# A change to a kernel

A Trainium2 kernel in raw Bass. Each change is traced through the code before it is run; then its result is given, and at the end why.

## The inputs

From the reference program:

~~~python
D_MODEL = 1024
BATCH = 1
SEQ = 128
DEPTH = 2
DEC_BATCH = 1
DEC_SEQ = 256
PAST_LEN = 128
GRID_W = 64
N_MIXERS = 2
N_MLSTM_LAYERS = (DEPTH + 1) // 2
N_ATTN_LAYERS = DEPTH // 2
EPS = 1e-6
M_HEADS = 4
M_DQK = D_MODEL // (2 * M_HEADS)
M_DV = D_MODEL // M_HEADS
M_CHUNK = 128
M_CONV_W = 3
M_QK_DIM = 2 * M_HEADS * M_DQK
M_V_DIM = M_HEADS * M_DV
M_IN_DIM = M_QK_DIM + M_V_DIM + M_V_DIM + 4 * M_HEADS
M_F_BIAS_LO = 3.0
M_F_BIAS_HI = 6.0
A_HEADS = 16
A_KV_HEADS = 4
A_HEAD_DIM = D_MODEL // A_HEADS
A_ROPE_AXIS = A_HEAD_DIM // 2
ROPE_THETA = 10000.0
Q_BLOCK = 128
A_QKV_DIM = (A_HEADS + 2 * A_KV_HEADS) * A_HEAD_DIM
P_HEADS = 8
P_NKEYS = 128
P_NEXPERTS = P_NKEYS * P_NKEYS
P_DKEY = 256
P_TOPK = 16
P_TOKEN_BLOCK = 128
kernel_name = 'hybrid_mlstm_gqa_peer_diffusion_step'
~~~

The reference program's inputs, by name, type and shape:

~~~text
x_prompt: float32 [1, 128, 1024]
x_sample: float32 [1, 256, 1024]
state_mlstm_C: float32 [1, 1, 2, 4, 128, 256]
state_mlstm_n: float32 [1, 1, 2, 4, 128]
state_mlstm_m: float32 [1, 1, 2, 4]
cache_attn_k: float32 [1, 1, 4, 128, 64]
cache_attn_v: float32 [1, 1, 4, 128, 64]
c: float32 [1, 1024]
c_ctx: float32 [1024]
ada_w: float32 [2, 1024, 6144]
ada_b: float32 [2, 6144]
norm_g: float32 [2, 2, 1024]
final_g: float32 [1024]
mlstm_w_in: float32 [1, 1024, 3088]
mlstm_conv_w: float32 [1, 3, 1024]
mlstm_conv_b: float32 [1, 1024]
mlstm_gate_b: float32 [1, 16]
mlstm_head_g: float32 [1, 1024]
mlstm_w_out: float32 [1, 1024, 1024]
attn_w_qkv: float32 [1, 1024, 1536]
attn_q_g: float32 [1, 64]
attn_k_g: float32 [1, 64]
attn_w_out: float32 [1, 1024, 1024]
peer_w_q: float32 [2, 1024, 2048]
peer_subkeys: float32 [2, 8, 2, 128, 128]
peer_u: float32 [2, 16384, 1024]
peer_v: float32 [2, 16384, 1024]
~~~

## The kernel

This version passes the check below. Parts that the changes do not touch are left out, as marked.

~~~python
import concourse.bass as bass
from concourse import mybir
from contextlib import ExitStack
import numpy as np
F32 = mybir.dt.float32
U32 = mybir.dt.uint32
ALU = mybir.AluOpType
ACT = mybir.ActivationFunctionType
AX = mybir.AxisListType
P = 128
D = 1024
KC = D // P
EPS = 1e-6
DEPTH = 2
MH, DQK, DV = 4, 128, 256
KSCALE = DQK ** -0.5
AH, AKV, HD = 16, 4, 64
ASCALE = HD ** -0.5
QKV = (AH + 2 * AKV) * HD
PH, NKEYS, TOPK = 8, 128, 16
# ... lines 21 to 23 left out
GS = 2
GROUPS = SLOTS // GS
QUARTERS = 4
QH = PH // QUARTERS
RING = 6
AHEAD = 7
WC = 256
WRING = 3
# ... lines 32 to 39 left out
BLOCKS = {"P": [0], "S": [1, 2]}
# ... lines 41 to 49 left out
def plan():
    def norm(l, w, g):
        for b in BLOCKS[g]:
            yield ("NORM", l, w, b)
            yield ("NT", l, w, b)
    def mlstm(g):
        nb = len(BLOCKS[g])
        yield from norm(0, 0, g)
        yield from (("MLQK", g, h) for h in range(2))
        for h in range(2):
# ... lines 60 to 73 stand in the diff
        nb = len(BLOCKS[g])
        yield from norm(1, 0, g)
# ... lines 76 to 78 left out
        yield from ((k, g, b, kv) for b in range(nb) for kv in range(AKV) for k in ("AS", "AP", "AV"))
        yield ("T2", 1, g)
        yield from (("OUT", 1, g, h) for h in range(2))
    def choice(l, g, b, quarters, queries):
        for q in quarters:
            if queries:
                yield ("PQ", l, g, q)
            yield from ((k, l, g, b, q) for k in ("PS", "PT", "PC", "PG"))
# ... lines 87 to 93 stand in the diff
        done = spent = 0
        chosen = QUARTERS - sum(s[0] == "PG" and (s[1], BLOCKS[s[2]][s[3]]) == (l, b) for s in steps)
        for s in steps:
            upto = min(int((GROUPS - 4) * spent / total), chosen * GROUPS // QUARTERS - AHEAD * (chosen < QUARTERS))
            if upto > done:
                yield ("GROUPS", l, b, done, upto)
                done = upto
            yield s
            spent += cost(s)
            chosen += s[0] == "PG" and (s[1], BLOCKS[s[2]][s[3]]) == (l, b)
# ... lines 104 to 119 stand in the diff
        if q == 2:
            yield from ((k, 0, "P", 0, 0) for k in ("PT", "PC", "PG"))
    first, others, every = range(1), range(1, QUARTERS), range(QUARTERS)
    later = list(mlstm("S"))
# ... lines 124 to 132 stand in the diff
    yield from spread(1, 1, [*choice(1, "S", 0, others, True), *choice(1, "S", 1, range(2), False), ("FG",), ("YOUT", 0)])
    yield from spread(1, 2, [*choice(1, "S", 1, range(2, QUARTERS), False), ("YOUT", 1)])
    yield ("YOUT", 2)
PLAN = list(plan())
# ... lines 137 to 143 stand in the diff
            order += [i + 1, i]
            i += 2
# ... lines 146 to 154 left out
def psum_tiles(s):
    k = s[0]
    nb = len(BLOCKS[s[1]]) if len(s) > 1 and s[1] in ("P", "S") else 0
    if k == "MOD":
        return "AADADADD"
    if k == "NT":
        return "AD"
    if k == "MLQK":
# ... lines 163 to 178 stand in the diff
        return "A" * (2 * len(BLOCKS[s[2]]) + 2)
    if k == "OUT":
        return "D" * (2 * len(BLOCKS[s[2]]))
    if k == "PQ":
        return "AAAA"
    if k == "PS":
        return "D" if s[4] else "DAA"
    if k == "AT":
        return "AAA"
    if k == "AS":
        return "AAAA"
    if k == "AP":
        return "DDDD"
    if k == "AV":
        return "D"
    if k in ("GATE", "FG"):
        return "AA"
    return ""
# ... lines 197 to 219 left out
def weight_loads(A):
    loads, turns, free_at, tiles = [], {}, {}, 0
    last_early = PLAN.index(("PS", 0, "P", 0, QUARTERS - 1))
    for i, s in enumerate(PLAN):
        for src, last in weight_tiles(s, A):
            n = len(loads)
            place = n % (WRING + RING * GS) if i <= last_early else n % WRING
            turns[place] = turns.get(place, 0) + 1
            loads.append((src, place, turns[place], free_at.get(place, 0)))
            free_at[place] = tiles + last + 1
# ... lines 230 to 239 stand in the diff
    def after(*kinds):
# ... lines 241 to 253 stand in the diff
    if s[0] == "AS" and who == "P":
# ... lines 255 to 264 left out
def trunk(nc, A, O):
    ctx = ExitStack()
    with ctx:
        def sb(name, shape, dt=F32):
            return ctx.enter_context(nc.sbuf_tensor(name, shape, dt))
        def sem(name):
            return ctx.enter_context(nc.semaphore(name))
# ... lines 272 to 274 left out
        xb = sb("xb", [P, 2, D])
        hT = sb("hT", [P, KC, 2 * P])
        small = sb("small", [P, NSMALL])
        diag = sb("diag", [P, RING * GS, P])
# ... lines 279 to 284 left out
        side = sb("side", [P, D])
# ... lines 286 to 290 left out
        arena = sb("arena", [P, ARENA])
# ... lines 292 to 294 left out
        ident, ones = cst("ident"), cst("ones")
        tri = cst("tri").rearrange("p (d n) -> p d n", d=2)
        mask = cst("mask").rearrange("p (d n) -> p d n", d=2)
# ... lines 298 to 313 left out
        raw, _ = area(at, KC, 2 * P + 2)
        hm, _ = area(at, 2, D)
        at += KC * (2 * P + 2)
        cv, at = area(at, KC, 2 * P)
        va, at = area(at, 2, MH, DV + 1)
        Cst, at = area(at, MH, DV + 1)
        W = xn[:, 0:512].rearrange("p (h n) -> p h n", n=P)
        WT = xn[:, 512:1024].rearrange("p (h n) -> p h n", n=P)
        Nn = sb("Nn", [P, MH, DV + 1])
        Nflat = Nn[:].rearrange("p a b -> p (a b)")
# ... lines 324 to 348 left out
        ig = cols(80, 16).rearrange("p (b d h) -> p b d h", b=2, d=2)
        nlf = cols(96, 16).rearrange("p (b d h) -> p b d h", b=2, d=2)
        bt = cols(112, 32).rearrange("p (b n) -> p b n", b=2)
        rcol = cols(144, 16).rearrange("p (b d h) -> p b d h", b=2, d=2)
        mst = cols(160, 8).rearrange("p (d h) -> p d h", d=2)
        rall, rmx, nMp = cols(168, 4), cols(172, 4), cols(176, 4)
        t12, ae = cols(180, 8), cols(188, 8)
# ... lines 356 to 361 stand in the diff
        gates_all = gtmp[:, 0].rearrange("p (b n) -> p b n", b=2)
        acc = ctx.enter_context(nc.psum_tensor("acc", [P, D], F32))
        banks = [ctx.enter_context(nc.psum_tensor(f"bank{i}", [P, 512], F32)) for i in range(BANKS)]
        inputs_in = sem("inputs_in")
        w_in = [sem(f"weights_in{i}") for i in range(WRING + RING * GS)]
        loads, last_use = weight_loads(A)
        rows_in = [sem(f"rows_in{i}") for i in range(RING * GS)]
        tile_full = sem("tile_full")
        act_freed, dve_freed = sem("act_emptied_tile"), sem("dve_emptied_tile")
        freed = {"A": act_freed, "D": dve_freed}
        act_step, dve_step = sem("act_step"), sem("dve_step")
        act_chain, dve_chain = sem("act_chain"), sem("dve_chain")
        zeroed = sem("zeroed")
# ... lines 375 to 380 stand in the diff
        dots, gelus, weighted, diags, summed = sem("dots"), sem("gelus"), sem("weighted"), sem("diags"), sem("summed")
        side_summed, side_zero = sem("side_summed"), sem("side_zero")
        sum_read, y_done, stored = sem("sum_read"), sem("y_done"), sem("stored")
# ... lines 384 to 394 stand in the diff
                total["acts"] += s[0] in ACT_ENDS
                total["dves"] += dve_ends(s)
            def begin(i):
# ... lines 398 to 407 stand in the diff
                return place["first"] + j + 1
            def by(j):
                return freed[owner[place["first"] + j][0]]
            def emptied(j):
                return owner[place["first"] + j][1]
            def next_of(sem, k=1):
                key = id(sem)
                seen[key] = seen.get(key, 0) + k
                return seen[key]
            def one():
                place["chain"] += 1
# ... lines 419 to 425 stand in the diff
            return slice(b * P, (b + 1) * P)
# ... lines 427 to 449 left out
        block = ctx.enter_context(nc.Block())
# ... lines 451 to 459 stand in the diff
        @block.gpsimd
        def _(pool):
            for n, (l, b) in enumerate(GORDER):
                for g in range(n * GROUPS, (n + 1) * GROUPS):
# ... lines 464 to 469 left out
                    for j in range(GS):
                        r = (g % RING) * GS + j
                        slot = (g - n * GROUPS) * GS + j
                        if g < RING:
                            pool.wait_ge(tile_full, last_use[WRING + r])
                        nc.gpsimd.indirect_dma_start(
                            out=rows[:, r, :], out_offset=None, in_=A["uv"],
                            in_offset=bass.IndirectOffsetOnAxis(ap=eidx[:, b, slot:slot + 1], axis=0))\
# ... lines 478 to 484 stand in the diff
                    pe.wait_ge(by(j - BANKS), emptied(j - BANKS))
                return tile(j)
            def mm(out, lhsT, rhs, start, stop):
                return nc.tensor.matmul(out, lhsT, rhs, start=start, stop=stop)
            def weights():
                _, place, turn, _ = loads[used[0]]
# ... lines 491 to 497 left out
            def transposes(out, ins):
                for i, a in enumerate(ins):
                    last = nc.tensor.transpose(out[:, i * P:(i + 1) * P], a, ident)
                return last
# ... lines 502 to 529 left out
            def group(order, n, slot, ring, turn, g):
                if g == 2 and n >= GROUPS:
                    pe.wait_ge(sum_read, n // GROUPS)
                if g is None or g >= 2:
                    add_up(order, n - 2, (ring - 2) % RING, g == 2)
# ... lines 535 to 541 stand in the diff
                tiles, by_act, by_dve, acts, dves = begin(n_entry)
                if by_act:
                    pe.wait_ge(act_freed, by_act)
# ... lines 545 to 578 left out
                elif k == "MLG":
                    nb = len(BLOCKS[s[1]])
                    t = open_tile(0)
# ... lines 582 to 589 stand in the diff
                        last = mm(t[:, b * 16 + 8:b * 16 + 16], ones, nlf[:, b].rearrange("p d h -> p (d h)"), True, True)
                    last.then_inc(tile_full, 1)
                elif k == "MLD":
# ... lines 593 to 606 stand in the diff
                    if g == "S" and b == d and k == "MLB":
                        pe.wait_ge(state_in, next_of(state_in, 32))
                    for i in range(2):
                        h = i + 2 * (k == "MLE")
                        if g == "S":
# ... lines 612 to 627 stand in the diff
                    for b in range(len(BLOCKS[g])):
# ... lines 629 to 683 left out
                elif k == "FG":
# ... lines 685 to 691 stand in the diff
            def copy_tile(j, out, n=512, view=None):
                act.wait_ge(tile_full, full(j))
                t = tile(j)[:, 0:n]
                f(out, view(t) if view else t, ACT.Copy).then_inc(act_freed, 1)
# ... lines 696 to 709 left out
            def last_groups(order, n):
                diagonals(order, n - 1, (n - 1) % RING)
# ... lines 712 to 718 stand in the diff
                tiles, by_act, by_dve, acts, dves = begin(n_entry)
# ... lines 720 to 737 left out
                elif k == "MOD":
                    for j in range(4):
                        act.wait_ge(tile_full, full(MOD_ROWS[j]))
# ... lines 741 to 746 stand in the diff
                    c = COND[b]
                    act.wait_ge(tile_full, full(0))
                    t = tile(0)
                    place = tok(b - (b > 0))
# ... lines 751 to 754 left out
                elif k == "MLQK":
                    _, g, half = s
# ... lines 757 to 759 left out
                elif k == "CONV":
                    _, g, half = s
# ... lines 762 to 767 left out
                elif k == "MLV":
                    _, g, half = s
                    nb = len(BLOCKS[g])
# ... lines 771 to 779 left out
                elif k == "MLD":
                    _, g, d, b = s
                    if g == "S" and b == d:
                        act.dma_start(Cst[:, :, 0:DV], A["state_mlstm_C"][0, 0, d].rearrange("h p v -> p h v"))\
                            .then_inc(state_in, 16)
# ... lines 785 to 797 stand in the diff
                        for i in range(2):
                            h = i + 2 * (k == "MLE")
                            act.wait_ge(tile_full, full(2 * i))
                            t = tile(2 * i)
                            f(Nn[:, h, :], t[:, 0:DV + 1], ACT.Copy, scale=ae[:, h:h + 1]).then_inc(act_freed, 1)
# ... lines 803 to 815 stand in the diff
                    for b in range(len(BLOCKS[s[1]])):
                        act.wait_ge(mean_sq, next_of(mean_sq))
                        f(sd[:, 0:MH], ms[:, 0:MH], ACT.Sqrt).then_inc(root, 1)
                elif k == "MLO":
                    nb = len(BLOCKS[s[1]])
# ... lines 821 to 827 stand in the diff
                    for b in range(nb):
                        for i in range(2):
                            act.wait_ge(tile_full, full(2 * b + i))
# ... lines 831 to 879 left out
                    copy_tile(2, kTa[:, :, tok(b + (g == "S"))], 512, lambda t: t.rearrange("p (v n) -> p v n", n=P))
# ... lines 881 to 895 left out
                elif k == "YOUT":
                    b = s[1]
                    rsqrt_parts(x[:, b, :])
                    act.wait_ge(y_done, next_of(y_done))
                    store(O["y_prompt"][0] if b == 0 else O["y_sample"][0, tok(b - 1), :], x[:, b, :])
            act.wait_ge(stored, 16 * sent["stored"])
# ... lines 902 to 908 stand in the diff
            def rsqrt(n, width):
                V.tensor_scalar(ms[:, 0:n], ssq[:, 0:n], 1.0 / width, EPS, ALU.mult, ALU.add).then_inc(mean_sq, 1)
                dve.wait_ge(root, next_of(root))
# ... lines 912 to 957 left out
            def last_groups(b):
                def body(order, n):
                    weigh(b, n - 1, SLOTS - GS, (n - 1) % RING)
                    if has_side(order, (n - 1) % RING):
# ... lines 962 to 968 stand in the diff
                tiles, by_act, by_dve, acts, dves = begin(n_entry)
# ... lines 970 to 1034 left out
                elif k == "MLG":
                    g = s[1]
                    nb = len(BLOCKS[g])
# ... lines 1038 to 1044 left out
                    kinds = gtmp[:, 0, 0:16 * nb].rearrange("p (e k h) -> p e k h", k=2, h=MH)
# ... lines 1046 to 1052 left out
                    dve.wait_ge(soft_gate, next_of(soft_gate))
                    V.tensor_tensor(flat[1], flat[1], part[3], ALU.add).then_inc(log_gate, 1)
                    if g == "P":
# ... lines 1056 to 1096 stand in the diff
                        h = i + 2 * (k == "MLE")
                        if g == "S":
                            dve.wait_ge(by(2 * i), emptied(2 * i))
                            dve.wait_ge(tile_full, full(2 * i + 1))
# ... lines 1101 to 1108 left out
                    dve.wait_ge(by(3 if g == "S" else 1), emptied(3 if g == "S" else 1))
                    V.tensor_scalar(den, Nn[:, :, DV], -1.0, None, ALU.mult).then_inc(dve_chain, one())
# ... lines 1111 to 1117 stand in the diff
                    out = hm[:, b, :].rearrange("p (h v) -> p h v", v=DV)
                    if d == 0:
                        V.tensor_tensor(out, Nn[:, :, 0:DV], bc(rden, DV), ALU.mult).then_inc(dve_step, 1)
                    else:
                        V.tensor_tensor(Nn[:, :, 0:DV], Nn[:, :, 0:DV], bc(rden, DV), ALU.mult).then_inc(dve_chain, one())
                        dve.wait_ge(dve_chain, noted())
# ... lines 1124 to 1160 stand in the diff
                        dve.wait_ge(dve_chain, noted())
                        V.tensor_reduce(ssq[:, 0:MH], Nn[:, :, 0:DV], AX.X, ALU.add).then_inc(dve_chain, one())
                        dve.wait_ge(dve_chain, noted())
                        rsqrt(MH, DV)
                        last = V.tensor_tensor(h4, h4, bc(rstd[:, 0:MH], DV), ALU.mult)
                        if b < len(BLOCKS[s[1]]) - 1:
# ... lines 1167 to 1181 stand in the diff
                    nb = len(BLOCKS[g])
                    if l == 1 and g == "P" and half == 0:
# ... lines 1184 to 1196 left out
                                last.then_inc(dve_chain, one())
# ... lines 1198 to 1203 stand in the diff
                    q = s[4]
# ... lines 1205 to 1357 left out
_OUTS = [("y_prompt", (1, 128, 1024)), ("y_sample", (1, 256, 1024)), ("new_C", (1, 1, 2, 4, 128, 256)),
# ... lines 1359 to 1366 left out
    half = HD // 4
# ... lines 1368 to 1389 left out
    layers, _, n = w.shape
# ... lines 1391 to 1405 left out
    keys = v["peer_subkeys"].reshape(DEPTH, QUARTERS, 2 * QH * NKEYS, P)
# ... lines 1407 to 1409 left out
    A = {n: nc.dram_tensor(f"in_{n}", a.shape, mybir.dt.from_np(a.dtype), kind="ExternalInput").ap() for n, a in arrays.items()}
    O = {n: nc.dram_tensor(f"out_{n}", shape, F32, kind="ExternalOutput").ap() for n, shape in _OUTS}
# ... lines 1412 to 1414 left out
~~~

## The check

Each version is built for the chip and then run in the instruction-level simulator with its race detector on. The run must end, and the outputs must be finite and agree with the reference within bounds. A version can fail by a data race, a semaphore race, a deadlock, NaN or inf, wrong values, a read of memory that it has not written, or a refusal by the build. The simulator fills memory that was never written with NaN and refuses most reads of bytes that still belong to an earlier tile.

## Change 1, to the kernel above

~~~diff
--- before.py
+++ after.py
@@ -60,14 +60,15 @@
             yield ("CONV", g, h)
             yield ("MLV", g, h)
         yield ("MLG", g)
+        yield ("MLH", g)
         for d in range(2):
             order = list(range(nb))[::1 - 2 * d]
             for n, b in enumerate(order):
                 yield from ((k, g, d, b) for k in ("MLD", "MLW", "MLA", "MLB", "MLE"))
-                if g == "P" or n < nb - 1:
+                if n < nb - 1:
                     yield from ((k, g, d, b) for k in ("MLC", "MLK", "MLU"))
         yield ("MLN", g)
-        yield from (("MLO", g, h) for h in range(2))
+        yield from ((k, g, h) for h in range(2) for k in ("MLO", "MLM"))
         yield ("T2", 0, g)
         yield from (("OUT", 0, g, h) for h in range(2))
     def attention(g):
@@ -87,7 +88,7 @@
     def cost(s):
         both = "S" in s
         return {"MLQK": 13, "MLV": 13, "MLO": 13, "OUT": 13, "PQ": 13, "AQKV": 13, "AS": 4, "AP": 5, "AV": 5, "MOD": 10}.get(s[0], 0) / (2 - both) \
-            or {"MLD": 4, "MLW": 4, "MLA": 4, "MLB": 4, "MLE": 5, "MLC": 3, "MLK": 2, "MLU": 5, "MLG": 8, "MLN": 10, "PS": 4, "PC": 5, "PG": 7, "PT": 5, "AN": 15, "CONV": 6, "NT": 4}.get(s[0], 6)
+            or {"MLD": 4, "MLW": 4, "MLA": 4, "MLB": 4, "MLE": 5, "MLC": 3, "MLK": 2, "MLU": 5, "MLG": 5, "MLH": 4, "MLM": 3, "MLN": 10, "PS": 4, "PC": 5, "PG": 7, "PT": 5, "AN": 15, "CONV": 6, "NT": 4}.get(s[0], 6)
     def spread(l, b, steps):
         steps = list(steps)
         total = sum(cost(s) for s in steps)
@@ -104,16 +105,19 @@
         yield ("GATE", l, b)
         yield ("GROUPS", l, b, done, GROUPS)
         yield ("FIN", l, b)
-    def between(steps, extra):
-        for s in steps:
-            if s in extra:
-                yield extra[s]
-            yield s
+    def cell(kinds, d):
+        return [(k, "P", d, 0) for k in kinds]
     yield ("INIT",)
+    yield ("NORM", 0, 0, 0)
     yield from (("MOD", 0, q) for q in range(2))
-    yield from between(mlstm("P"), {("MLB", "P", 0, 0): ("MOD", 0, 2), ("MLC", "P", 0, 0): ("MOD", 0, 3),
-                                    ("MLB", "P", 1, 0): ("MOD", 0, 4), ("MLC", "P", 1, 0): ("MOD", 0, 5)})
-    yield from between(norm(0, 1, "P"), {("NT", 0, 1, 0): ("MOD", 1, 0)})
+    yield from (("NT", 0, 0, 0), ("MLG", "P"), ("MLQK", "P", 0), ("MLH", "P"), ("MLQK", "P", 1))
+    yield from (("CONV", "P", 0), ("MLV", "P", 0), ("CONV", "P", 1))
+    yield from (*cell(["MLD"], 0), *cell(["MLD"], 1), ("MLV", "P", 1), *cell(["MLW"], 0), *cell(["MLW"], 1))
+    yield from (*cell(["MLA"], 0), *cell(["MLA"], 1), ("MLO", "P", 0), *cell(["MLB", "MLE"], 0), *cell(["MLB", "MLE"], 1))
+    yield from (("MOD", 0, 2), ("MLO", "P", 1), ("MLN", "P"), ("MLM", "P", 0), ("MLM", "P", 1), ("T2", 0, "P"), ("MOD", 0, 3))
+    yield from (*cell(["MLC"], 0), *cell(["MLC"], 1), *cell(["MLK"], 0), *cell(["MLK"], 1))
+    yield from (("OUT", 0, "P", 0), *cell(["MLU"], 0), ("OUT", 0, "P", 1), *cell(["MLU"], 1))
+    yield from (("NORM", 0, 1, 0), ("MOD", 0, 4), ("NT", 0, 1, 0))
     for q in range(QUARTERS):
         yield ("PQ", 0, "P", q)
         yield ("PS", 0, "P", 0, q)
@@ -124,9 +128,9 @@
     quarter = {q: [(k, 0, "P", 0, q) for k in ("PT", "PC", "PG")] for q in others}
     start = [*quarter[1], *later[0:4], *quarter[2], later[4], *quarter[3], later[5], later[6]]
     later = [s for s in later if s not in start]
-    yield from spread(0, 0, [*start, *later, *norm(0, 1, "S"), *choice(0, "S", 0, first, True)])
+    yield from spread(0, 0, [*start, *later, ("MOD", 0, 5), *norm(0, 1, "S"), *choice(0, "S", 0, first, True)])
     yield from spread(0, 1, [*choice(0, "S", 0, others, True), *choice(0, "S", 1, every, False),
-                             *(("MOD", 1, q) for q in range(1, 6))])
+                             *(("MOD", 1, q) for q in range(6))])
     yield from spread(0, 2, [*attention("P"), *norm(1, 1, "P"), *choice(1, "P", 0, every, True)])
     yield ("CACHE",)
     yield from spread(1, 0, [*attention("S"), *norm(1, 1, "S"), *choice(1, "S", 0, first, True)])
@@ -137,7 +141,7 @@
 FIRST_SCORES = ("PS", 0, "P", 0, 0)
 def in_order(who):
     late = {"P": (), "A": ("NT", "MLQK", "MLV", "MLO", "AQKV", "PQ", "OUT", "T2", "PS", "MLB", "MLE", "AS"),
-            "D": ("NT", "MLQK", "MLV", "MLO", "AQKV", "PQ", "OUT", "T2", "PS", "MLB", "MLE", "MLU", "MOD", "AS", "AP", "AV")}[who]
+            "D": ("NT", "MLQK", "MLV", "MLO", "MLM", "AQKV", "PQ", "OUT", "T2", "PS", "MLB", "MLE", "MLU", "MOD", "AS", "AP", "AV")}[who]
     order, i = [], 0
     while i < len(PLAN):
         if PLAN[i][0] in late and PLAN[i + 1][0] == "GROUPS":
@@ -163,16 +167,14 @@
         return "AAAA"
     if k in ("MLV", "MLO", "AQKV"):
         return "A" * (2 * nb)
-    if k == "MLG":
-        return "DD"
-    if k == "MLD":
-        return "DD"
+    if k in ("MLG", "MLH", "MLD"):
+        return "D"
+    if k in ("MLW", "MLC"):
+        return "" if s[1:3] == ("P", 1) else "D"
     if k == "MLA":
         return "A"
     if k in ("MLB", "MLE"):
         return "AD" * 2 if s[1] == "S" else "D" * 2
-    if k == "MLC":
-        return "D"
     if k == "MLU":
         return "D" * MH
     if k == "T2":
@@ -230,10 +232,10 @@
         tiles += len(psum_tiles(s))
     return loads, free_at
 ACT_ENDS = ("INIT", "CONV")
-IDLE = {"P": ("INIT", "MLW", "MLK", "NORM", "CONV", "MLN", "PT", "PC", "PG", "AN", "FIN", "YOUT", "CACHE"), "A": ("MLK", "PT", "PC", "OUT", "FIN", "AP", "AV"),
-        "D": ("INIT", "MLQK", "PQ", "AQKV", "T2", "CACHE", "GATE", "FG")}
+IDLE = {"P": ("INIT", "MLK", "NORM", "CONV", "MLN", "MLM", "PT", "PC", "PG", "AN", "FIN", "YOUT", "CACHE"), "A": ("MLH", "MLK", "MLM", "PT", "PC", "OUT", "FIN", "AP", "AV"),
+        "D": ("INIT", "MLQK", "MLO", "PQ", "AQKV", "T2", "CACHE", "GATE", "FG")}
 def dve_ends(s):
-    return s[0] in ("MLV", "MLG", "MLE", "MLN", "MLO", "OUT", "PT", "PC", "PG", "AN", "FIN", "YOUT", "NORM") \
+    return s[0] in ("MLV", "MLH", "MLE", "MLN", "MLM", "OUT", "PT", "PC", "PG", "AN", "FIN", "YOUT", "NORM") \
         or (s[0] == "MOD" and s[2] in (1, 4))
 def needed(i, who):
     s = PLAN[i]
@@ -241,13 +243,31 @@
         return max(j for j in range(i) if PLAN[j][0] in kinds) + 1
     if s in [(k, *FIRST_SCORES[1:]) for k in ("PT", "PC", "PG")]:
         return PLAN.index(FIRST_SCORES) + 1
-    if s[0] in ("MLQK", "MLV", "MLG", "PQ", "AQKV"):
+    if s[0] in ("MLQK", "MLV", "MLG", "MLH", "MLW", "MLC", "MLN", "PQ", "AQKV") and not (s[0] in ("MLW", "MLC") and who == "P"):
         return after("NT")
+    if s[0] in ("MLW", "MLA", "MLC", "MLU") and who == "P":
+        return after("CONV")
+    if s[0] in ("MLB", "MLE") and who == "P":
+        return PLAN.index(("MLA", *s[1:])) + 1
+    if s[0] == "CONV" and who == "D":
+        return PLAN.index(("MLQK", *s[1:])) + 1
+    if s[0] == "MLD" and who == "P" or s[0] == "MLA" or s[0] == "CONV" and who == "A":
+        return after("NT")
+    if s == ("MLB", "P", 1, 0) and who == "D":
+        return PLAN.index(("MLE", "P", 0, 0)) + 1
+    if s[0] in ("MLD", "MLB", "MLE", "MLK", "MLU", "MLO") and s[1] == "P":
+        return after("NT")
+    if s[0] == "MLM":
+        return PLAN.index(("MLO", *s[1:])) + 1
+    if s[0] == "T2" and s[1] == 0 and who != "D":
+        return PLAN.index(("MLM", s[2], 1)) + 1
+    if s[0] == "NT" and who == "P":
+        return PLAN.index(("NORM", *s[1:])) + 1
     if s[0] == "MOD":
         return after("INIT")
     if s[0] == "MLO" and who == "P":
         return after("NT")
-    if s[0] == "OUT" and who == "P":
+    if s[0] == "OUT":
         return after("T2")
     if s[0] == "PS" and who != "D":
         return after("PQ")
@@ -356,6 +376,16 @@
         dww, dw = cols(196, 8), cols(204, 8)
         den, rden = cols(212, 4), cols(216, 4)
         mpp = cols(220, 4)
+        def cell(g, d):
+            if (g, d) != ("P", 1):
+                return (W, WT, Cst, rall, nMp, t12, ae, dww, dw)
+            second = [side[:, 8 * i:8 * i + n] for i, n in enumerate((4, 4, 8, 8, 8, 8))]
+            return (hm[:, 1, 0:512].rearrange("p (h n) -> p h n", n=P), hm[:, 1, 512:1024].rearrange("p (h n) -> p h n", n=P),
+                    va[:, 1], *second)
+        def weighed_keys(g, d):
+            return diag[:].rearrange("p a b -> p (a b)")[:, 512 * d:512 * d + 512].rearrange("p (h n) -> p h n", n=P) if g == "P" else W
+        def shared(g, d):
+            return 0 if g == "P" else d
         smx, nsmx, rsum, rrs = cols(224, 4), cols(228, 4), cols(232, 4), cols(236, 4)
         gsum, grec = cols(224, 2 * QH), cols(224 + 2 * QH, QH)
         gtmp = xn[:, 0:128].rearrange("p (a n) -> p a n", a=4)
@@ -375,6 +405,8 @@
         squares, mean_sq, root = sem("squares"), sem("mean_sq"), sem("root")
         convolved, abs_gate, soft_gate, log_gate = sem("convolved"), sem("abs_gate"), sem("soft_gate"), sem("log_gate")
         decay_rows, maxima, probs_raw = sem("decay_rows"), sem("maxima"), sem("probs_raw")
+        prompt_in, sample_in = sem("prompt_in"), sem("sample_in")
+        probs_done, keys_weighed = sem("probs_done"), sem("keys_weighed")
         carry_in, carry_exp, state_in, state_out = sem("carry_in"), sem("carry_exp"), sem("state_in"), sem("state_out")
         key_pairs, cache_in, row_max, kv_done = sem("key_pairs"), sem("cache_in"), sem("row_max"), sem("kv_done")
         tops, top_exp, experts_chosen = sem("tops"), sem("top_exp"), sem("experts_chosen")
@@ -384,11 +416,12 @@
         def places(who):
             owner, seen = [], {}
             place = {"first": 0, "chain": 0}
-            before = []
+            before, held = [], 0
             total = {"A": 0, "D": 0, "acts": 0, "dves": 0}
             for s in PLAN:
-                held = {"MLW": 2, "MLA": 1, "MLK": 1}.get(s[0], 0)
                 before.append((len(owner), total["A"], total["D"] - held, total["acts"], total["dves"]))
+                shared = len(s) > 2 and s[1:3] == ("P", 0)
+                held += {"MLD": 1, "MLW": len(psum_tiles(s)) - 1, "MLA": shared - 1, "MLC": len(psum_tiles(s)), "MLK": shared - 1}.get(s[0], 0)
                 for e in psum_tiles(s):
                     total[e] += 1
                     owner.append((e, total[e]))
@@ -398,10 +431,13 @@
                 place["first"] = before[i][0]
                 s = PLAN[i]
                 if s[0] in (*IDLE[who], "GROUPS") or (s[0] == "PS" and who == "A" and s[4]) \
-                        or (s[0] == "MLU" and who == "A" and s[1] == "S"):
+                        or (s[0] == "MLU" and who == "A" and s[1] == "S") \
+                        or (s[0] in ("MLD", "MLB", "MLE") and who == "A" and s[1] == "P"):
                     return 0, 0, 0, 0, 0
                 counts = before[needed(i, who)]
                 return (0, counts[1], 0, 0, 0) if s[0] == "PS" and who == "P" else counts
+            def of(step):
+                return before[PLAN.index(step)][0] - place["first"]
             def tile(j):
                 return banks[(place["first"] + j) % BANKS]
             def full(j):
@@ -419,7 +455,7 @@
                 return 1
             def noted():
                 return place["chain"]
-            return begin, tile, full, by, emptied, next_of, one, noted
+            return begin, of, tile, full, by, emptied, next_of, one, noted
         def weight_place(i):
             return wt[:, i, :] if i < WRING else rows[:, i - WRING, :]
         def tok(b):
@@ -451,9 +487,11 @@
         @block.sync
         def _(sp):
             sp.dma_start(small[:], A["small"]).then_inc(inputs_in, 16)
-            sp.dma_start(x[:, 0, :], A["x_prompt"][0]).then_inc(inputs_in, 16)
-            sp.dma_start(x[:, 1:3, :], A["x_sample"][0].rearrange("(b p) n -> p b n", p=P)).then_inc(inputs_in, 16)
-            for src, place, turn, free in loads:
+            for n, (src, place, turn, free) in enumerate(loads):
+                if n == 2:
+                    sp.dma_start(x[:, 0, :], A["x_prompt"][0]).then_inc(prompt_in, 16)
+                if n == WRING + RING * GS:
+                    sp.dma_start(x[:, 1:3, :], A["x_sample"][0].rearrange("(b p) n -> p b n", p=P)).then_inc(sample_in, 16)
                 if free:
                     sp.wait_ge(tile_full, free)
                 sp.dma_start(weight_place(place)[:, 0:src.shape[1]], src).then_inc(w_in[place], 16)
@@ -478,7 +516,7 @@
                             .then_inc(rows_in[r], 16)
         @block.tensor
         def _(pe):
-            begin, tile, full, by, emptied, next_of, one, noted = places("P")
+            begin, of, tile, full, by, emptied, next_of, one, noted = places("P")
             used = [0]
             def open_tile(j):
                 if full(j) > BANKS:
@@ -535,7 +573,7 @@
             def last_groups(order, n):
                 add_up(order, n - 2, (n - 2) % RING, False)
                 add_up(order, n - 1, (n - 1) % RING, False)
-            pe.wait_ge(inputs_in, 48)
+            pe.wait_ge(inputs_in, 16)
             for n_entry in in_order("P"):
                 s = PLAN[n_entry]
                 k = s[0]
@@ -582,8 +620,10 @@
                     for b in range(nb):
                         last = product(t[:, b * 16:b * 16 + 16], lambda q: hT[:, q, tok(b)], lambda q: w_gate[:, q, :])
                     last.then_inc(tile_full, 1)
+                elif k == "MLH":
+                    nb = len(BLOCKS[s[1]])
                     pe.wait_ge(log_gate, next_of(log_gate))
-                    t = open_tile(1)
+                    t = open_tile(0)
                     for b in range(nb):
                         for d in range(2):
                             mm(t[:, b * 16 + d * 4:b * 16 + d * 4 + 4], tri[:, d, :], nlf[:, b, d, :], True, True)
@@ -593,14 +633,22 @@
                     _, g, d, b = s
                     pe.wait_ge(decay_rows, next_of(decay_rows))
                     t = open_tile(0)
-                    mm(t[:], ones, W.rearrange("p h n -> p (h n)"), True, True).then_inc(tile_full, 1)
-                    t = open_tile(1)
-                    for h in range(MH):
-                        last = mm(t[:, h * P:(h + 1) * P], cv[:, h, tok(b)], cv[:, 4 + h, tok(b)], True, True)
-                    last.then_inc(tile_full, 1)
+                    mm(t[:], ones, cell(g, d)[0].rearrange("p h n -> p (h n)"), True, True).then_inc(tile_full, 1)
+                elif k == "MLW":
+                    _, g, d, b = s
+                    if d == shared(g, d):
+                        t = open_tile(0)
+                        for h in range(MH):
+                            last = mm(t[:, h * P:(h + 1) * P], cv[:, h, tok(b)], cv[:, 4 + h, tok(b)], True, True)
+                        last.then_inc(tile_full, 1)
                 elif k == "MLA":
-                    pe.wait_ge(by(-1), emptied(-1))
-                    transposes(open_tile(0), [W[:, h, :] for h in range(MH)]).then_inc(tile_full, 1)
+                    _, g, d, b = s
+                    if (g, d) == ("P", 0):
+                        pe.wait_ge(probs_done, 1)
+                    else:
+                        scores = of(("MLW", g, shared(g, d), b))
+                        pe.wait_ge(by(scores), emptied(scores))
+                    transposes(open_tile(0), [cell(g, d)[0][:, h, :] for h in range(MH)]).then_inc(tile_full, 1)
                 elif k in ("MLB", "MLE"):
                     _, g, d, b = s
                     per = 2 if g == "S" else 1
@@ -612,16 +660,21 @@
                             t = open_tile(per * i)
                             mm(t[:, 0:DV + 1], cv[:, h, tok(b)], Cst[:, h, :], True, True).then_inc(tile_full, 1)
                         t = open_tile(per * i + per - 1)
-                        mm(t[:, 0:DV + 1], WT[:, h, :], va[:, b, h, :], True, True).then_inc(tile_full, 1)
+                        mm(t[:, 0:DV + 1], cell(g, d)[1][:, h, :], va[:, b, h, :], True, True).then_inc(tile_full, 1)
                 elif k == "MLC":
                     _, g, d, b = s
-                    transposes(open_tile(0), [cv[:, 4 + h, tok(b)] for h in range(MH)]).then_inc(tile_full, 1)
+                    if d == shared(g, d):
+                        transposes(open_tile(0), [cv[:, 4 + h, tok(b)] for h in range(MH)]).then_inc(tile_full, 1)
                 elif k == "MLU":
                     _, g, d, b = s
-                    pe.wait_ge(by(-1), emptied(-1))
+                    if (g, d) == ("P", 0):
+                        pe.wait_ge(keys_weighed, 1)
+                    else:
+                        keys = of(("MLC", g, shared(g, d), b))
+                        pe.wait_ge(by(keys), emptied(keys))
                     for h in range(MH):
                         t = open_tile(h)
-                        mm(t[:, 0:DV + 1], W[:, h, :], va[:, b, h, :], True, True).then_inc(tile_full, 1)
+                        mm(t[:, 0:DV + 1], weighed_keys(g, d)[:, h, :], va[:, b, h, :], True, True).then_inc(tile_full, 1)
                 elif k == "T2":
                     _, l, g = s
                     src = hm if l == 0 else qkv
@@ -685,7 +738,7 @@
                     on_all_partitions(0, lambda q: cst("final_g")[:, q:q + 1])
         @block.scalar
         def _(act):
-            begin, tile, full, by, emptied, next_of, one, noted = places("A")
+            begin, of, tile, full, by, emptied, next_of, one, noted = places("A")
             sent = {"stored": 0, "state_out": 0}
             def f(out, in_, func, **kw):
                 return nc.scalar.activation(out, in_, func, **kw)
@@ -712,7 +765,7 @@
             def store(out, in_):
                 act.dma_start(out, in_).then_inc(stored, 16)
                 sent["stored"] += 1
-            act.wait_ge(inputs_in, 48)
+            act.wait_ge(inputs_in, 16)
             for n_entry in in_order("A"):
                 s = PLAN[n_entry]
                 k = s[0]
@@ -741,6 +794,10 @@
                         t = tile(MOD_ROWS[j])
                         f(mod_rows[:, j % 2, :], t[:, 0:WC], ACT.Copy).then_inc(act_freed, 1)
                 elif k == "NORM":
+                    if s == ("NORM", 0, 0, 0):
+                        act.wait_ge(prompt_in, 16)
+                    if s == ("NORM", 0, 0, 1):
+                        act.wait_ge(sample_in, 16)
                     rsqrt_parts(x[:, s[3], :], normed(s))
                 elif k == "NT":
                     _, l, w, b = s
@@ -785,13 +842,14 @@
                         act.dma_start(Cst[:, :, DV], A["state_mlstm_n"][0, 0, d].rearrange("h p -> p h"), allow_slow_non_contiguous=True)\
                             .then_inc(state_in, 16)
                 elif k == "MLW":
+                    W_, _, _, _, nMp_, t12_, ae_, _, _ = cell(*s[1:3])
                     act.wait_ge(maxima, next_of(maxima))
-                    f(ae, t12, ACT.Exp).then_inc(act_chain, one())
+                    f(ae_, t12_, ACT.Exp).then_inc(act_chain, one())
                     for h in range(MH):
-                        last = f(W[:, h, :], W[:, h, :], ACT.Exp, bias=nMp[:, h:h + 1])
+                        last = f(W_[:, h, :], W_[:, h, :], ACT.Exp, bias=nMp_[:, h:h + 1])
                     last.then_inc(probs_raw, 1)
                 elif k == "MLA":
-                    copy_tile(0, WT.rearrange("p h n -> p (h n)"))
+                    copy_tile(0, cell(*s[1:3])[1].rearrange("p h n -> p (h n)"))
                 elif k in ("MLB", "MLE"):
                     if s[1] == "S":
                         act.wait_ge(act_chain, noted())
@@ -803,13 +861,13 @@
                 elif k == "MLC":
                     _, g, d, b = s
                     act.wait_ge(carry_in, next_of(carry_in))
-                    f(dw, dww, ACT.Exp).then_inc(carry_exp, 1)
+                    f(cell(g, d)[8], cell(g, d)[7], ACT.Exp).then_inc(carry_exp, 1)
                 elif k == "MLU":
                     _, g, d, b = s
                     if g == "P":
                         act.wait_ge(by(MH - 1), emptied(MH - 1))
-                        act.dma_start(O["new_C"][0, 0, d].rearrange("h p v -> p h v"), Cst[:, :, 0:DV]).then_inc(state_out, 16)
-                        act.dma_start(O["new_n"][0, 0, d].rearrange("h p -> p h"), Cst[:, :, DV], allow_slow_non_contiguous=True).then_inc(state_out, 16)
+                        act.dma_start(O["new_C"][0, 0, d].rearrange("h p v -> p h v"), cell(g, d)[2][:, :, 0:DV]).then_inc(state_out, 16)
+                        act.dma_start(O["new_n"][0, 0, d].rearrange("h p -> p h"), cell(g, d)[2][:, :, DV], allow_slow_non_contiguous=True).then_inc(state_out, 16)
                         act.dma_start(O["new_m"][0, 0, d:d + 1, :], mst[0:1, d, :]).then_inc(state_out, 16)
                         sent["state_out"] += 3
                 elif k == "MLN":
@@ -821,7 +879,8 @@
                     for i in range(2 * nb):
                         act.wait_ge(tile_full, full(i))
                         t = tile(i)
-                        f(Nflat[:, i * WC:(i + 1) * WC], t[:, 0:WC], ACT.Sigmoid).then_inc(act_freed, 1)
+                        out = Nflat[:, i * WC:(i + 1) * WC] if s[1] == "S" else xb[:, 1, (2 * s[2] + i) * WC:(2 * s[2] + i + 1) * WC]
+                        f(out, t[:, 0:WC], ACT.Sigmoid).then_inc(act_freed, 1)
                 elif k == "T2":
                     _, l, g = s
                     nb = len(BLOCKS[g])
@@ -902,7 +961,7 @@
             act.wait_ge(state_out, 16 * sent["state_out"])
         @block.vector
         def _(dve):
-            begin, tile, full, by, emptied, next_of, one, noted = places("D")
+            begin, of, tile, full, by, emptied, next_of, one, noted = places("D")
             V = nc.vector
             def bc(ap, n):
                 return ap.unsqueeze(len(ap.shape)).to_broadcast([*ap.shape, n])
@@ -962,7 +1021,7 @@
                         add_up(n - 1, (n - 1) % RING)
                 return body
             V.memset(cs[:], 0.0).then_inc(zeroed, 1)
-            dve.wait_ge(inputs_in, 48)
+            dve.wait_ge(inputs_in, 16)
             for n_entry in in_order("D"):
                 s = PLAN[n_entry]
                 k = s[0]
@@ -1056,41 +1115,49 @@
                         V.memset(mst, 0.0).then_inc(dve_chain, one())
                     else:
                         V.tensor_copy(mst.rearrange("p d h -> p (d h)"), cst("m0")).then_inc(dve_chain, one())
-                    dve.wait_ge(tile_full, full(1))
-                    t = tile(1)
+                elif k == "MLH":
+                    nb = len(BLOCKS[s[1]])
+                    dve.wait_ge(tile_full, full(0))
+                    t = tile(0)
                     V.tensor_copy(bt[:, 0:nb, :], t[:, 0:16 * nb].rearrange("p (b n) -> p b n", n=16)).then_inc(dve_freed, 1)
-                    dve.wait_ge(by(1), emptied(1))
+                    dve.wait_ge(by(0), emptied(0))
                     V.tensor_tensor(rcol[:, 0:nb].rearrange("p b d h -> p b (d h)"), ig[:, 0:nb].rearrange("p b d h -> p b (d h)"),
                                         bt[:, 0:nb, 0:8], ALU.add).then_inc(dve_step, 1)
                 elif k == "MLD":
                     _, g, d, b = s
                     each = lambda m: m.unsqueeze(1).to_broadcast([P, MH, P])
-                    V.tensor_tensor(WT, each(tri[:, d, :]), bc(nlf[:, b, d, :], P), ALU.mult).then_inc(dve_chain, one())
-                    V.tensor_tensor(W, each(ident), bc(ig[:, b, d, :], P), ALU.mult).then_inc(dve_chain, one())
-                    dve.wait_ge(dve_chain, noted())
-                    V.tensor_tensor(W, W, WT, ALU.add).then_inc(decay_rows, 1)
+                    W_, WT_ = cell(g, d)[0:2]
+                    V.tensor_tensor(WT_, each(tri[:, d, :]), bc(nlf[:, b, d, :], P), ALU.mult).then_inc(dve_chain, one())
+                    V.tensor_tensor(W_, each(ident), bc(ig[:, b, d, :], P), ALU.mult).then_inc(dve_chain, one())
+                    dve.wait_ge(dve_chain, noted())
+                    V.tensor_tensor(W_, W_, WT_, ALU.add).then_inc(decay_rows, 1)
                 elif k == "MLW":
                     _, g, d, b = s
                     each = lambda m: m.unsqueeze(1).to_broadcast([P, MH, P])
-                    dve.wait_ge(tile_full, full(-2))
-                    t = tile(-2).rearrange("p (h n) -> p h n", n=P)
-                    V.tensor_reduce(rall, t, AX.X, ALU.max).then_inc(dve_chain, one())
-                    V.tensor_tensor(W, t, each(mask[:, d, :]), ALU.add).then_inc(dve_freed, 1)
-                    dve.wait_ge(by(-2), emptied(-2))
-                    V.tensor_reduce(rmx, W, AX.X, ALU.max).then_inc(dve_chain, one())
+                    W_, _, _, rall_, nMp_, t12_, _, _, _ = cell(g, d)
+                    sums = of(("MLD", *s[1:]))
+                    dve.wait_ge(tile_full, full(sums))
+                    t = tile(sums).rearrange("p (h n) -> p h n", n=P)
+                    V.tensor_reduce(rall_, t, AX.X, ALU.max).then_inc(dve_chain, one())
+                    V.tensor_tensor(W_, t, each(mask[:, d, :]), ALU.add).then_inc(dve_freed, 1)
+                    dve.wait_ge(by(sums), emptied(sums))
+                    V.tensor_reduce(rmx, W_, AX.X, ALU.max).then_inc(dve_chain, one())
                     dve.wait_ge(dve_chain, noted())
                     V.tensor_tensor(rmx, rmx, mst[:, d, :], ALU.max).then_inc(dve_chain, one())
                     dve.wait_ge(dve_chain, noted())
-                    V.tensor_tensor(t12[:, 0:4], mst[:, d, :], rmx, ALU.subtract).then_inc(dve_chain, one())
-                    V.tensor_scalar(nMp, rmx, -1.0, None, ALU.mult).then_inc(dve_chain, one())
-                    dve.wait_ge(dve_chain, noted())
-                    V.tensor_tensor(t12[:, 4:8], bt[:, b, 4 * d:4 * d + 4], nMp, ALU.add).then_inc(maxima, 1)
+                    V.tensor_tensor(t12_[:, 0:4], mst[:, d, :], rmx, ALU.subtract).then_inc(dve_chain, one())
+                    V.tensor_scalar(nMp_, rmx, -1.0, None, ALU.mult).then_inc(dve_chain, one())
+                    dve.wait_ge(dve_chain, noted())
+                    V.tensor_tensor(t12_[:, 4:8], bt[:, b, 4 * d:4 * d + 4], nMp_, ALU.add).then_inc(maxima, 1)
                 elif k == "MLA":
-                    dve.wait_ge(tile_full, full(-1))
-                    t = tile(-1)
+                    _, g, d, b = s
+                    scores = of(("MLW", g, shared(g, d), b))
+                    dve.wait_ge(tile_full, full(scores))
+                    t = tile(scores)
                     dve.wait_ge(probs_raw, next_of(probs_raw))
-                    Wf = W.rearrange("p h n -> p (h n)")
-                    V.scalar_tensor_tensor(Wf, t[:], KSCALE, Wf, ALU.mult, ALU.mult).then_inc(dve_freed, 1)
+                    Wf = cell(g, d)[0].rearrange("p h n -> p (h n)")
+                    V.scalar_tensor_tensor(Wf, t[:], KSCALE, Wf, ALU.mult, ALU.mult)\
+                        .then_inc(probs_done if (g, d) == ("P", 0) else dve_freed, 1)
                 elif k in ("MLB", "MLE"):
                     _, g, d, b = s
                     for i in range(2):
@@ -1111,7 +1178,7 @@
                     dve.wait_ge(dve_chain, noted())
                     V.tensor_tensor(den, den, Nn[:, :, DV], ALU.max).then_inc(dve_chain, one())
                     dve.wait_ge(dve_chain, noted())
-                    V.tensor_tensor(den, den, ae[:, 4:8], ALU.max).then_inc(dve_chain, one())
+                    V.tensor_tensor(den, den, cell(g, d)[6][:, 4:8], ALU.max).then_inc(dve_chain, one())
                     dve.wait_ge(dve_chain, noted())
                     V.reciprocal(rden, den).then_inc(dve_chain, one())
                     dve.wait_ge(dve_chain, noted())
@@ -1124,37 +1191,36 @@
                         V.tensor_tensor(out, out, Nn[:, :, 0:DV], ALU.add).then_inc(dve_step, 1)
                 elif k == "MLC":
                     _, g, d, b = s
-                    V.tensor_tensor(mpp, mst[:, d, :], rall, ALU.max).then_inc(dve_chain, one())
-                    dve.wait_ge(dve_chain, noted())
-                    V.tensor_tensor(dww[:, 0:4], mst[:, d, :], mpp, ALU.subtract).then_inc(dve_chain, one())
-                    dve.wait_ge(dve_chain, noted())
-                    V.tensor_tensor(dww[:, 4:8], rcol[:, b, d, :], mpp, ALU.subtract).then_inc(carry_in, 1)
+                    rall_, dww_ = cell(g, d)[3], cell(g, d)[7]
+                    V.tensor_tensor(mpp, mst[:, d, :], rall_, ALU.max).then_inc(dve_chain, one())
+                    dve.wait_ge(dve_chain, noted())
+                    V.tensor_tensor(dww_[:, 0:4], mst[:, d, :], mpp, ALU.subtract).then_inc(dve_chain, one())
+                    dve.wait_ge(dve_chain, noted())
+                    V.tensor_tensor(dww_[:, 4:8], rcol[:, b, d, :], mpp, ALU.subtract).then_inc(carry_in, 1)
                     V.tensor_tensor(mst[:, d, :], mpp, bt[:, b, 8 + 4 * d:12 + 4 * d], ALU.subtract).then_inc(dve_chain, one())
                     dve.wait_ge(dve_chain, noted())
                 elif k == "MLK":
                     _, g, d, b = s
+                    dw_ = cell(g, d)[8]
                     dve.wait_ge(carry_exp, next_of(carry_exp))
-                    V.tensor_scalar(dw[:, 4:8], dw[:, 4:8], KSCALE, None, ALU.mult).then_inc(dve_chain, one())
-                    dve.wait_ge(dve_chain, noted())
-                    dve.wait_ge(tile_full, full(-1))
-                    t = tile(-1)
-                    V.tensor_tensor(W, t[:].rearrange("p (h n) -> p h n", n=P), bc(dw[:, 4:8], P), ALU.mult).then_inc(dve_freed, 1)
+                    V.tensor_scalar(dw_[:, 4:8], dw_[:, 4:8], KSCALE, None, ALU.mult).then_inc(dve_chain, one())
+                    dve.wait_ge(dve_chain, noted())
+                    keys = of(("MLC", g, shared(g, d), b))
+                    dve.wait_ge(tile_full, full(keys))
+                    V.tensor_tensor(weighed_keys(g, d), tile(keys)[:].rearrange("p (h n) -> p h n", n=P), bc(dw_[:, 4:8], P), ALU.mult)\
+                        .then_inc(keys_weighed if (g, d) == ("P", 0) else dve_freed, 1)
                 elif k == "MLU":
                     _, g, d, b = s
-                    if g == "P" and d == 1:
-                        dve.wait_ge(state_out, 48)
                     for h in range(MH):
                         dve.wait_ge(tile_full, full(h))
                         t = tile(h)
                         if g == "P":
-                            last = V.tensor_copy(Cst[:, h, :], t[:, 0:DV + 1])
+                            last = V.tensor_copy(cell(g, d)[2][:, h, :], t[:, 0:DV + 1])
                         else:
                             last = V.scalar_tensor_tensor(Cst[:, h, :], Cst[:, h, :], dw[:, h:h + 1], t[:, 0:DV + 1],
                                                           ALU.mult, ALU.add)
                         last.then_inc(dve_freed, 1)
                 elif k == "MLN":
-                    if s[1] == "P":
-                        dve.wait_ge(state_out, 96)
                     for b in range(len(BLOCKS[s[1]])):
                         h4 = hm[:, b, :].rearrange("p (h v) -> p h v", v=DV)
                         V.tensor_tensor(Nn[:, :, 0:DV], h4, h4, ALU.mult).then_inc(dve_chain, one())
@@ -1167,15 +1233,14 @@
                             last.then_inc(dve_chain, one())
                             dve.wait_ge(dve_chain, noted())
                     last.then_inc(dve_step, 1)
-                elif k == "MLO":
+                elif k == "MLM":
                     _, g, half = s
                     nb = len(BLOCKS[g])
-                    for j in range(2):
-                        for b in range(nb):
-                            i = j * nb + b
-                            dve.wait_ge(by(i), emptied(i))
-                            h1 = hm[:, b, (2 * half + j) * DV:(2 * half + j + 1) * DV]
-                            last = V.tensor_tensor(h1, h1, Nflat[:, i * WC:(i + 1) * WC], ALU.mult)
+                    for b in range(nb):
+                        h2 = hm[:, b, 2 * half * DV:(2 * half + 2) * DV].rearrange("p (j v) -> p j v", v=DV)
+                        o = Nflat[:, 0:2 * nb * WC].rearrange("p (j b n) -> p j b n", b=nb, n=WC)[:, :, b, :] if g == "S" \
+                            else xb[:, 1, 2 * half * DV:(2 * half + 2) * DV].rearrange("p (j v) -> p j v", v=DV)
+                        last = V.tensor_tensor(h2, h2, o, ALU.mult)
                     last.then_inc(dve_step, 1)
                 elif k == "OUT":
                     _, l, g, half = s
@@ -1198,6 +1263,8 @@
                     last.then_inc(dve_step, 1)
                 elif k == "PS":
                     n = slice(2 * QH * s[4], 2 * QH * (s[4] + 1))
+                    if s == FIRST_SCORES:
+                        dve.wait_ge(state_out, 96)
                     dve.wait_ge(tile_full, full(0))
                     V.tensor_copy(sc[:, n, :], tile(0)[:].rearrange("p (e n) -> p e n", n=NKEYS)).then_inc(dve_freed, 1)
                 elif k == "PT":
~~~

### Trace

1. Hunks in order.
- Plan: new steps `MLH` (split from `MLG`) and `MLM` (split from `MLO`). The prompt schedule is written by hand with its two mLSTM directions interleaved. `MOD 0 5` and `MOD 1 0` move later.
- `in_order`: `MLM` joins the DVE late list. `psum_tiles`: `MLG`, `MLH`, `MLD` have one D tile each, and `MLW`/`MLC` of ("P",1) have none.
- `IDLE`, `dve_ends` and `needed` get new entries, so many steps wait on earlier counts.
- `cell`, `weighed_keys`, `shared`: direction 1 of the prompt lives in `hm[:,1]`, `va[:,1]` and `side[:,0:48]`; weighed keys go in `diag`.
- Semaphores `prompt_in`, `sample_in`, `probs_done`, `keys_weighed`; `held` becomes a running count; `of(step)` is added.
- SP spreads the x loads among the weights.
- PE, ACT and DVE bodies follow. `MLO` sigmoids of the prompt go to `xb[:,1]`. The `state_out` waits move to `FIRST_SCORES`.

2. Does `held` agree with the real frees? Prompt: MLD0 +1, MLD1 +1 gives 2. MLW0 adds 1-1, still 2. MLW1 has no tile, giving 1. MLA0 is `shared` True, so 1-1 = 0 and held stays 1. MLA1 gives 0. MLC0 +1, MLC1 0, MLK0 0, MLK1 -1 gives 0. Sample: +1, 0, -1, then +1, -1. The running count balances.

3. Do `dve_freed` values follow tile numbers? D tiles are sums0 = n, sums1 = n+1, scores = n+2. DVE frees sums0 in MLW0, sums1 in MLW1 and scores in MLA1 (`probs_done if (g, d) == ("P", 0) else dve_freed`). The key tile is freed in MLK1, before OUT0's D tiles. The order matches.

4. Can the banks deadlock? `BANKS` has its definition left out; with `acc` taking two of the eight banks, at most six remain. Take a = sums0, a+1 = sums1, MLV P1 = a+2..a+3, scores = a+4, MLA0 = a+5, MLA1 = a+6. The last needs sums0, freed in MLW0, which needs only the sums tile. MLA1 on PE needs the scores emptied, which needs `probs_raw` 2; ACT gives that in MLW1, before its own MLA0. Key tile c: MLU0 reaches c+6 after MLK1. No cycle appears with six.

5. Which waits protect the direction-0 products? PE MLA0 waits `probs_done` 1, and MLB0 waits counts after MLA0, which include the ACT copy of `WT`. MLB1 waits counts after MLA1. PE MLU0 waits `keys_weighed` 1, and MLU1 waits for the key tile's free, given by MLK1's write. Each semaphore has one increment, so no mixing.

6. Do the borrowed buffers hold something live? `hm` and `raw` start at the same `at`, so `hm[:,1]` lies over raw channels 3 to 7. MLD1 writes it on DVE after CONV P1. The bodies of CONV are left out, so whether ACT still reads `raw` then is not shown. `va[:,1]` is idle for one block; who sets its ones column for the sample is left out. `diag` has 1536 columns and keys use 0..1023. Its next writer is ACT in GROUPS, after ACT has met NT(0,1,0)'s tile, which PE issues after MLU1. `side` has the same shelter against GROUPS, though its zeroing is left out.

7. The state stores: 3 DMAs per direction, 6 in all, 6*16 = 96. DVE waits `state_out` 96 at `FIRST_SCORES` before its free. ACT MLV S waits counts after the sample's NT, which include that free, so `va[:,1]` is not overwritten early. MLD S takes the default counts, covering `Cst`. The removed 48-wait guarded one shared `Cst`, now two.

8. Inputs: `small` alone is 16. x_prompt is waited by ACT in NORM(0,0,0) and x_sample in NORM(0,0,1), both before their first squares. x_sample is issued before load 15's own wait.

9. Gates: does DVE MLD see `nlf`? PE MLH waits `log_gate`, DVE MLH waits PE's tile, and MLD follows. `bt` is covered by `dve.wait_ge(by(0), emptied(0))`. `rcol` ends in `dve_step`; its reader MLC P comes after MLB P1, whose wait on counts after MLE0 includes MLH. Closed for the prompt; the sample's MLD takes default counts.

10. The same question for `hm`. MLE with d = 1 ends `V.tensor_tensor(out, out, Nn[:, :, 0:DV], ALU.add).then_inc(dve_step, 1)`. MLN begins by reading `h4 = hm[:, b, :]` and writing `Nn`. Its order came from `begin`, formerly with default counts. Now `MLN` is in the list returning `after("NT")`, whose `dves` value predates every MLE of the same group. For the sample, direction 1 runs b = 1 and then b = 0. The last MLE writes `hm[:,0]`, there is no MLC after it (`n < nb - 1` false), and MLN reads `hm[:,0]` first. A GROUPS entry may or may not stand between.

11. And MLN to MLM in the prompt? MLN has nb = 1, so the branch `if b < len(BLOCKS[s[1]]) - 1` with the chain wait is not taken, and the last multiply only increments `dve_step`. MLM P0 reads `h2` from the same columns. `needed` gives `PLAN.index(("MLO", "P", 0)) + 1`, a place before MLB0. MLM P1 uses MLO P1 + 1, which also stands before MLN. Neither count holds MLN's `dve_step`. No step stands between MLN and MLM0 in the plan. For the sample MLO follows MLN, so there MLM is covered.

12. Does DVE queue order cover this? The Trainium skill's page "VectorE: DVE Perf Modes" says the DRAIN does not make a same-engine read-after-write safe without a semaphore. The kernel's own DVE code waits `dve_chain` or its own `dve_freed` between dependent operations. The DVE lines after `begin` are left out; an unconditional wait on the engine's last `dve_step` there would close both places. The added rule that ("MLB","P",1,0) on D waits for MLE P0 suggests the counts are the means. Against that, the first PT/PC/PG already share one early count in the kernel above.

13. Remaining MLM and MLO: the prompt's sigmoids fill `xb[:,1]` 0..1023. MLM0 waits ACT's two frees of MLO0. The sample's MLO1 takes default counts and so waits MLM0 before overwriting `Nflat`. Operands are fp32, with at most one PSUM input each. `OUT` after T2 is ordered by tiles.

14. Weighing: tile counts, banks, new semaphores and state stores hold. The weak points are `hm` from MLN to MLM P0, on every schedule, and `hm` from the last MLE to MLN S, both without a printed wait. The prompt one would be met first. The forecast is a data race on `hm`, tempered by the unseen DVE waits after `begin`.

Verdict before the run: it fails with a data race (chance of passing: 50 in 100).

### Result

The version failed with a data race.

~~~text
RaceCondition: Single-core race (core 0)
READ(arena) without proper synchronization with prior op WRITE(arena) which is DVE instruction #106, but this READ is only synchronized with DVE instructions through #105.
Prior Instruction I-12812 : DVE TensorTensor wait:S[dve_chain]>=51 out=[dt.float32@arena_set+1024:[[8220, 128], [1, 1024]]] in=[dt.float32@arena_set+1024:[[8220, 128], [1, 1024]], dt.float32@st_set+60:[[240, 128], [1, 4], [0, 256]]] op=AluOpType.mult  update:S[dve_step]++1
Current Instruction I-12819 : DVE TensorTensor wait:S[dve_chain]>=51 out=[dt.float32@arena_set+1024:[[8220, 128], [1, 512]]] in=[dt.float32@arena_set+1024:[[8220, 128], [1, 512]], dt.float32@xb_set+1024:[[2048, 128], [1, 512]]] op=AluOpType.mult  update:S[dve_step]++1
~~~

## Trying a fix

Step 11 found this fault: DVE instruction #106, I-12812, is the last multiply of `MLN` for the prompt, signalled only on `dve_step`, and I-12819 is `MLM` for half 0 reading 512 of its columns at `arena_set+1024`, synchronized only through #105. The count of `MLM` must include `MLN`; the gap of step 10 is mended too.

~~~diff
--- before.py
+++ after.py
@@ -244,4 +244,6 @@
     if s in [(k, *FIRST_SCORES[1:]) for k in ("PT", "PC", "PG")]:
         return PLAN.index(FIRST_SCORES) + 1
+    if s[0] == "MLN" and who == "D":
+        return after("MLE")
     if s[0] in ("MLQK", "MLV", "MLG", "MLH", "MLW", "MLC", "MLN", "PQ", "AQKV") and not (s[0] in ("MLW", "MLC") and who == "P"):
         return after("NT")
@@ -259,5 +261,5 @@
         return after("NT")
     if s[0] == "MLM":
-        return PLAN.index(("MLO", *s[1:])) + 1
+        return max(PLAN.index(("MLO", *s[1:])), PLAN.index(("MLN", s[1]))) + 1
     if s[0] == "T2" and s[1] == 0 and who != "D":
         return PLAN.index(("MLM", s[2], 1)) + 1
~~~

`MLM` takes counts from after both `MLO` and `MLN`, so the `dve_step` of the last `MLN` multiply is included; `MLN` on DVE takes counts from after the last `MLE`. Every counted step stands earlier in the queues and `held` is 0 there, so no deadlock is expected. The patch rests on a likely DVE wait on `dve_step` after `begin`. A further race in the left-out bodies, hidden until now, is the main risk. Chance of passing: 72 in 100.

The patched version passed the check.

The run bears out the `MLM` line as a cure for the race on `hm`; the version was not run on a chip. The `MLN` line closes the gap of step 10, but no run tested it alone. For `MLM` of prompt half 0 the new counts also take in the frees of `MLO` half 1 and `("MOD", 0, 2)`. The try guessed that left-out DVE lines wait for `dve_step`.

## Why change 1 failed

The rule that decides the case is that the counts of `MLM` must include `MLN`, the last writer of `hm`. It comes from the message and from the Trainium skill's "VectorE: DVE Perf Modes": queue order does not make a same-engine read-after-write safe. In the starting kernel the multiply sat in `MLO`, which followed `MLN` and had no early count for the DVE.

Chip harm is unclear. The stale data measured there was the writer's last columns or a small statistic, while this read takes the first half of a 1024-column write.

The trace in hindsight. The forecast before the first run was right. Step 11 decided it, and it holds: it found the chain wait that is not taken and the count that predates `MLN`.

Step 10 named a second gap, from the last `MLE` to `MLN` in the sample. No message shows it; the patched version closes it with `return after("MLE")`. The early count that step 10 names is also that of the prompt's `MLN`, though the step followed up only the sample. The check did not name that pair; `("MOD", 0, 2)` stands between, and its DVE lines are left out.

Step 12 left open an unconditional `dve_step` wait after `begin`; the failing run rules out one that covers this pair. Steps 4 and 6 rest partly on left-out lines (`BANKS`, the body of `CONV`, the ones column of `va`). The patched version, with those places unchanged, shows no error in the simulator only.

To carry over. When a step's wait is cut back to the counts of a named earlier step and the plan is reordered, check for every schedule that those counts include the last writer of each operand and the last reader of whatever the step overwrites, or that another wait covers them. On the Vector engine, a writer on the same engine needs this check too.
